# A change to a kernel

A Trainium2 kernel in Tile. Each change is traced through the code before it is run; then its result is given, and at the end why.

## The inputs

From the reference program:

~~~python
D_MODEL = 1024
BATCH = 1
SEQ = 128
DEPTH = 2
DEC_BATCH = 1
DEC_SEQ = 512
PAST_LEN = 128
GRID_W = 64
N_MOD = 9
D_FF = 2816
EPS = 1e-6
POOL_GROUPS = 4
POOL_GW = 64
POOL_W = POOL_GROUPS * POOL_GW
POOL_WINDOWS = (2, 4, 8, 16)
SGU_GROUPS = 4
SGU_GW = 64
SGU_W = SGU_GROUPS * SGU_GW
CHUNK = 128
MLA_HEADS = 8
QK_NOPE = 64
QK_ROPE = 32
V_HEAD = 64
Q_LORA = 256
KV_LORA = 128
MLA_W = MLA_HEADS * V_HEAD
ROPE_THETA = 10000.0
Q_BLOCK = 128
CONV_W = 256
CONV_K = 3
N_BRANCH = 4
IN_WIDTHS = (POOL_W, SGU_W, SGU_W, Q_LORA, KV_LORA, QK_ROPE, CONV_W, CONV_W, CONV_W)
IN_SPLITS = tuple(int(v) for v in np.cumsum(IN_WIDTHS)[:-1])
D_IN = int(sum(IN_WIDTHS))
kernel_name = 'hybrid_diffusion_parallel_mixer_step'
_drawn_inputs = setup_inputs
def setup_inputs(seed: int = 0) -> dict:
    key = jax.random.key(seed)
    ks = iter(jax.random.split(key, 40))
    def nrm(shape, scale):
        return jax.random.normal(next(ks), shape, jnp.float32) * scale
    def gain(shape):
        return 1.0 + nrm(shape, 0.02)
    D, L = D_MODEL, DEPTH
    return {
        'x_prompt': nrm((BATCH, SEQ, D), 1.0),
        'x_sample': nrm((DEC_BATCH, DEC_SEQ, D), 1.0),
        'cache_ckv': nrm((DEC_BATCH, DEPTH, PAST_LEN, KV_LORA), 1.0),
        'cache_krope': nrm((DEC_BATCH, DEPTH, PAST_LEN, QK_ROPE), 1.0),
        'c': nrm((DEC_BATCH, D), 1.0),
        'c_ctx': nrm((D,), 1.0),
        'w_mod': nrm((L, D, N_MOD * D), 0.5 * D ** -0.5),
        'b_mod': nrm((L, N_MOD * D), 0.01),
        'g_pre': gain((L, 3, D)),
        'g_post': gain((L, 3, D)),
        'w_ffn_gu': nrm((L, 2, D, 2 * D_FF), D ** -0.5),
        'w_ffn_dn': nrm((L, 2, D_FF, D), D_FF ** -0.5),
        'w_in': nrm((L, D, D_IN), D ** -0.5),
        'w_pool': nrm((L, POOL_GROUPS, POOL_GW, POOL_GW), POOL_GW ** -0.5),
        'pool_scale': gain((L, POOL_W)),
        'g_sgu': gain((L, SGU_W)),
        'w_sgu': nrm((L, SGU_GROUPS, CHUNK, CHUNK), CHUNK ** -0.5),
        'b_sgu': 1.0 + nrm((L, SGU_GROUPS, CHUNK), 0.01),
        'g_q': gain((L, Q_LORA)),
        'w_uq': nrm((L, Q_LORA, MLA_HEADS * (QK_NOPE + QK_ROPE)), Q_LORA ** -0.5),
        'g_kv': gain((L, KV_LORA)),
        'w_ukv': nrm((L, KV_LORA, MLA_HEADS * (QK_NOPE + V_HEAD)), KV_LORA ** -0.5),
        'conv_w': nrm((L, CONV_K, CONV_W), CONV_K ** -0.5),
        'w_br_pool': nrm((L, POOL_W, D), POOL_W ** -0.5),
        'w_br_sgu': nrm((L, SGU_W, D), SGU_W ** -0.5),
        'w_br_mla': nrm((L, MLA_W, D), MLA_W ** -0.5),
        'w_br_conv': nrm((L, CONV_W, D), CONV_W ** -0.5),
        'w_gate': nrm((L, D, N_BRANCH * D), D ** -0.5),
        'b_gate': nrm((L, N_BRANCH * D), 0.01),
        'w_o': nrm((L, D, D), D ** -0.5),
    }
def setup_inputs(seed=0):
    import zlib
    import numpy as np
    out = dict(_drawn_inputs(seed))
    spreads = {}
    factors = {'cache_ckv': 8.0,
     'cache_krope': 8.0,
     'b_mod': 2.977,
     'g_post': 5.329,
     'pool_scale': 8.0,
     'g_sgu': 8.0,
     'b_sgu': 8.0,
     'g_q': 8.0,
     'g_kv': 2.87,
     'b_gate': 8.0}
    for name, (base, spread) in spreads.items():
        noise = np.random.default_rng([zlib.crc32(name.encode()), seed]).standard_normal(out[name].shape)
        drawn = base * np.exp(spread * noise) if base else spread * noise
        out[name] = __import__('jax').numpy.asarray(drawn.astype(out[name].dtype))
    for name, factor in factors.items():
        out[name] = (out[name] * factor).astype(out[name].dtype)
    return out
~~~

## The kernel

This version passes the check below. Parts that the changes do not touch are left out, as marked.

~~~python
from contextlib import ExitStack
import numpy as np
import concourse.bass as bass
import concourse.tile as tile
from concourse import mybir
from concourse.masks import make_identity
F32 = mybir.dt.float32
F32R = mybir.dt.float32r
BF16 = mybir.dt.bfloat16
I32 = mybir.dt.int32
AF = mybir.ActivationFunctionType
ALU = mybir.AluOpType
AX = mybir.AxisListType
P = 128
DEPTH = 2
D = 1024
KC = 8
# ... lines 18 to 27 left out
PADW = 672
PO, SO = 8, 152
PTW = 5 * 256 + P
WN = 4 * NK + 2 * 1152 + 2 * PTW + T
Z_KV, Z_KR, Z_CQ, Z_ZP, Z_T, Z_C, Z_SQ = 0, T, 2 * T, 4 * T, 4 * T + 2 * PADW, 4 * T + 5 * PADW, 4 * T + 7 * PADW
LN2 = 0.6931471805599453
C_BMOD, C_GPRE, C_GPOST, C_BGATE = 0, 72, 96, 120
C_PSC, C_GSGU, C_GQ, C_GKV, C_CONV = 152, 154, 156, 158, 159
C_N = 165
IN_UNITS = ("ckv", "kr", "cq0", "cq1", "zp0", "zp1", "zc0", "zx0", "zb0",
            "zc1", "zx1", "zb1", "u0", "u1")
class Task:
    def __init__(self, name, fn, units=(), side=0, gen=(None, 0), lo="v"):
        self.name, self.fn, self.units, self.side, self.gen, self.lo = name, fn, units, side, gen, lo
class Kernel:
    def __init__(self, tc, ctx, a):
        self.tc, self.nc, self.ctx, self.a = tc, tc.nc, ctx, a
        self.n = 0
    def nm(self, s):
        self.n += 1
        return f"{s}_{self.n}"
    def setup(self):
        tc, nc, ctx, a = self.tc, self.nc, self.ctx, self.a
        pool = lambda name, bufs, **kw: ctx.enter_context(tc.tile_pool(name=name, bufs=bufs, **kw))
        self.const = pool("const", 1)
        self.slots = pool("slots", 1)
        self.wp = pool("wp", 3)
        self.tp = pool("tp", 4)
# ... lines 56 to 67 left out
        self.par, self.mod, self.co = [], [], []
        for l in range(DEPTH):
            pt = c.tile([P, C_N], F32, name=f"par{l}")
            nc.scalar.dma_start(pt, a["params"][l])
            self.par.append(pt)
            self.mod.append(c.tile([P, 72, 2], F32, name=f"mod{l}"))
            self.co.append(c.tile([P, 6, KC, 2], F32, name=f"co{l}"))
        self.bg = c.tile([P, DEPTH, 32], F32, name="bg")
        for l in range(DEPTH):
            nc.vector.tensor_scalar_mul(self.bg[:, l, :], self.par[l][:, C_BGATE:C_BGATE + 32], 0.5)
        self.d_sc = self.dram.tile([P, 2, D], F32, name="d_sc")
        self.d_x = self.dram.tile([P, KC, T], F32, name="d_x")
        self.d_acc = self.dram.tile([KC, P, T], F32, name="d_acc")
    def ps(self):
        return self.psum.tile([P, 2, 512], F32, tag="ps", name=self.nm("ps"))
    def t3(self):
        return self.tp.tile([P, HW], F32, tag="t3", name=self.nm("t3"), bufs=5)
    def t6(self):
        return self.tp.tile([P, T], F32, tag="t6", name=self.nm("t6"), bufs=4)
    def s6(self):
        return self.tp.tile([P, T], F32, tag="s6", name=self.nm("s6"), bufs=3)
    def slot(self, s, dt):
        return self.slots.tile([P, KC, T], dt, tag=s, name=self.nm("slot" + s))
    def unit_tile(self, small, w, dt, tag):
        if small:
            return self.sp.tile([P, 256], dt, tag="s" + tag, name=self.nm("s" + tag),
                                bufs=2 if tag == "raw" else 3)[:, :w]
        return self.wp.tile([P, 1024], dt, tag=tag, name=self.nm(tag))[:, :w]
    def advance(self, small, upto):
        nc = self.nc
        st = self.streams[small]
        plan = st["plan"]
        n = st["limit"]
        if small and self.sp is None:
            return
        while st["split"] < min(n, upto):
            while st["dma"] < min(n, st["split"] + (2 if small else 3)):
                ap = plan[st["dma"]][0]
                r = self.unit_tile(small, ap.shape[-1], F32, "raw")
                nc.sync.dma_start(r, ap)
                st["raw"].append(r)
                st["dma"] += 1
            r = st["raw"].pop(0)
            w = r.shape[-1]
            h = self.unit_tile(small, w, F32R, "wh")
            lo = self.unit_tile(small, w, F32R, "wl")
            self.split(h, lo, r, nc.gpsimd if plan[st["split"]][1] == "g" else nc.vector)
            st["out"].append((h, lo))
            st["split"] += 1
    def split(self, h, lo, src, eng=None):
        self.nc.scalar.copy(h, src)
        (eng or self.nc.vector).tensor_sub(lo, src, h.bitcast(F32))
    def step(self, name=None, k=0):
        for _ in range(k):
            next(self.gens[name], None)
    def run(self, tasks):
        small = lambda u: u.shape[-1] <= 256
        self.streams = [dict(plan=[(u, t.lo) for t in tasks for u in t.units if small(u) == k],
                             dma=0, split=0, get=0, raw=[], out=[]) for k in (False, True)]
        for st in self.streams:
            st["limit"] = len(st["plan"])
        self.gens = {}
        self.sp = None
        for t in tasks:
            ws = []
            for u in t.units:
                st = self.streams[small(u)]
                st["get"] += 1
                self.advance(small(u), st["get"])
                ws.append(st["out"].pop(0))
            if t.units:
                for k in (True, False):
                    self.advance(k, self.streams[k]["get"] + 2)
            self.step(*t.gen)
            t.fn(*ws)
            for _ in range(t.side):
                if self.side is not None:
                    next(self.side, None)
    def mm3(self, out, sts, mvs):
        nc = self.nc
        n = len(sts)
        for k in range(n):
            (sh, sl), (mh, ml) = sts[k], mvs[k]
            nc.tensor.matmul(out, sh, mh, start=(k == 0), stop=False)
            nc.tensor.matmul(out, sh, ml, start=False, stop=False)
            nc.tensor.matmul(out, sl, mh, start=False, stop=(k == n - 1))
    def proj(self, ps, w, nk, mv, halves=(0, 1), k0=0, first=True, last=True):
        self.projs([(ps, w)], nk, mv, halves, k0, first, last)
    def projs(self, pw, nk, mv, halves, k0=0, first=True, last=True, hook=None):
# ... lines 157 to 164 stand in the diff
                    for hf in halves:
                        nc.tensor.matmul(ps[:, hf, :HW], st[:, ws], m[:, k0 + k, hf * HW:(hf + 1) * HW],
                                         start=(first and k == 0 and i == 0),
                                         stop=(last and k == nk - 1 and i == 2))
    def rsqrt(self, y, src, v, tmp, scale, v2=lambda t: t):
        nc = self.nc
        k = LN2 * 2.0 ** -23
        nc.scalar.activation(v2(v), src, AF.Identity, bias=self.eps[:], scale=scale)
        nc.scalar.activation(tmp, v.bitcast(I32), AF.Exp, bias=self.rsb[:, 1:2], scale=-k)
        nc.scalar.activation(y, v.bitcast(I32), AF.Exp, bias=self.rsb[:, 0:1], scale=-0.5 * k)
        nc.vector.scalar_tensor_tensor(tmp, tmp, -0.5, v, op0=ALU.mult, op1=ALU.mult)
        nc.vector.scalar_tensor_tensor(y, tmp, 1.5 + 1.67e-4, y, op0=ALU.add, op1=ALU.mult)
        nc.vector.scalar_tensor_tensor(tmp, y, -0.5, v, op0=ALU.mult, op1=ALU.mult)
        nc.vector.tensor_mul(tmp, tmp, y)
        nc.vector.scalar_tensor_tensor(y, tmp, 1.5, y, op0=ALU.add, op1=ALU.mult)
    def rms_r(self, y, ssq, scale):
        nc = self.nc
        n = ssq.shape[-1]
        ps = self.ps()
        for i in range(n // HW):
            nc.tensor.matmul(ps[:, i, :HW], self.ones, ssq[:, i * HW:(i + 1) * HW], start=True, stop=True)
        if n == HW:
            self.rsqrt(y, ps[:, 0, :HW], self.t3(), self.t3(), scale)
        else:
            self.rsqrt(y, ps[:, :, :HW], self.t6(), self.t6(), scale,
                       lambda t: t.rearrange("p (a b) -> p a b", a=2))
    def cond_silu(self):
        nc, a = self.nc, self.a
        sc = self.fp.tile([P, 2, D], F32, tag="sc", name=self.nm("sc"))
        self.sc = sc
# ... lines 195 to 208 stand in the diff
        loads = []
        def load(i):
            if i < len(todo):
                l, s, c = todo[i]
                wm = self.fp.tile([P, D], F32, tag="wm", name=self.nm("wm"), bufs=bufs)
                nc.sync.dma_start(wm, a["w_mod"][l, s * KC + c])
                loads.append(wm)
        for i in range(bufs - 1):
            load(i)
        yield
        for i, (l, s, c) in enumerate(todo):
            load(i + bufs - 1)
            wm = loads.pop(0)
            ch = s * KC + c
            for j in range(2):
                junk = self.fp.tile([P, D], BF16, tag="junk", name=self.nm("junk"), bufs=1)
# ... lines 225 to 247 stand in the diff
        nc = self.nc
        s = slice(hf * HW, (hf + 1) * HW)
        if post is not None:
            l, st = post
            ge = self.co[l][:, 3 + st]
            r1 = self.R[:, s]
            self.rms_r(r1, self.ssq[:, s], 0.25 / D)
            yield
        acc = self.acc[:, s]
        loc = lambda b, e: slice(b - hf * HW, e - hf * HW)
        late = nxt = None
# ... lines 259 to 264 left out
        if post is not None:
            nxt = scaled(self.f, 0, r1)
        for c in range(KC):
            q = nxt
            if post is not None:
                nxt = scaled(self.f, c + 1, r1)
                for (b, e, cd) in self.segs(hf):
                    nc.vector.scalar_tensor_tensor(self.x[:, c, b:e], q[:, loc(b, e)],
                                                   ge[:, c, cd:cd + 1], self.x[:, c, b:e],
                                                   op0=ALU.mult, op1=ALU.add)
            if out is not None:
                nc.sync.dma_start(out[:, c, s], self.x[:, c, s])
            if pre is not None:
                q = acc if c == 0 else (q if q is not None else self.t3())
                nc.scalar.activation(q, self.x[:, c, s], AF.Square)
                if late is not None:
                    nc.vector.tensor_add(acc, acc, late)
                late = q if c else None
            yield
        if pre is None:
            return
        nc.vector.tensor_add(acc, acc, late)
        l, st = pre
        r2 = self.R[:, s]
        self.rms_r(r2, acc, 1.0 / D)
        yield
        if self.hn is None:
            self.hn = (self.slot(self.hs[0], F32R), self.slot(self.hs[1], F32R))
        late = None
        nxt = scaled(self.x, 0, r2)
        for c in range(KC + 1):
            if c < KC:
                h = nxt
                nxt = scaled(self.x, c + 1, r2)
                for (b, e, cd) in self.segs(hf):
                    nc.scalar.activation(h[:, loc(b, e)], h[:, loc(b, e)], AF.Identity,
                                         bias=self.mod[l][:, 3 * st * KC + c, cd:cd + 1],
                                         scale=self.co[l][:, st, c, cd:cd + 1])
                nc.scalar.copy(self.hn[0][:, c, s], h)
            if late is not None:
                k, hk = late
                nc.vector.tensor_sub(self.hn[1][:, k, s], hk, self.hn[0][:, k, s].bitcast(F32))
            late = (c, h) if c < KC else None
            yield
    def evac_branch(self, ps, c, hf, prev):
        nc = self.nc
        s = slice(hf * HW, (hf + 1) * HW)
        if prev:
# ... lines 313 to 321 left out
    def boundary(self, prev, cur, post, pre):
        tasks = []
        def begin():
            prev["tail_begin"]()
            self.ssq, self.acc, self.R = self.s6(), self.s6(), self.s6()
            self.hn = prev["hn"]() if prev["hn"] is not None else None
            for hf in (0, 1):
                self.gens[hf] = self.chain(hf, post, pre, self.a["y"] if pre is None else None)
        def switch():
            prev["end"]()
            if pre is not None:
                self.h = self.hn
                cur["switch"]()
        def finish():
            for _ in self.gens[0]:
                pass
            if cur is not None:
                cur["begin"]()
        fst, snd = 1, 0
        tasks.append(Task("b_begin", begin))
        tail = prev["tail"]
        for mk in tail:
            tasks.append(mk(fst))
        steps = (0, 1, 2, 2, 2, 1, 1, 0, 1, 3, 3, 3) if len(tail) == 12 else (0, 1, 2, 2, 2, 2, 0, 4)
        for mk, n in zip(tail, steps):
            t = mk(snd)
            t.gen = (fst, n)
            tasks.append(t)
        tasks.append(Task("b_switch", switch, gen=(fst, 99)))
        if cur is None:
            tasks.append(Task("b_fin", finish))
            return tasks
        tasks.append(cur["pair"](fst, snd))
        steps = (2, 2, 2, 2, 0, 1, 4, 4) if len(cur["head"]) == 10 else (2, 2, 2, 2, 0, 4)
        for mk, n in zip(cur["head"][2:], steps):
            t = mk(fst)
            t.gen = (snd, n)
            tasks.append(t)
        tasks.append(Task("b_fin", finish))
        for mk in cur["head"]:
            t = mk(snd)
            t.side = cur["side"]
            tasks.append(t)
        return tasks
    def ffn(self, l, st, mod_todo, first=False):
        a, nc = self.a, self.nc
        wg = a["w_gu"][2 * l + st // 2]
        wd = a["w_dn"][2 * l + st // 2]
        S = {}
        def begin():
            self.ph = ExitStack()
            self.fp = self.ph.enter_context(self.tc.tile_pool(name=self.nm("ffn"), bufs=1))
            self.side = None
            if mod_todo:
                self.cond_silu()
                self.side = self.mods(mod_todo)
            S["act"] = None
        def end():
            if self.side is not None:
                for _ in self.side:
                    pass
            self.side = None
            self.ph.close()
        def gate_out(jj, ps, halves):
            t = S["t", jj, halves] = self.t6()
            for v, p in self.views(t, ps, halves):
                nc.scalar.activation(v, p, AF.Tanh, scale=0.5)
                nc.vector.scalar_tensor_tensor(v, v, 1.0, p, op0=ALU.add, op1=ALU.mult)
        def up_out(jj, ps, halves):
            t = S["t", jj, halves]
            for v, p in self.views(t, ps, halves):
                nc.vector.tensor_mul(v, v, p)
            s = slice(halves[0] * HW, (halves[-1] + 1) * HW)
            self.split(S["act"][0][:, jj, s], S["act"][1][:, jj, s], t[:, s])
        def new_act(j):
            if S.get("part") != j:
                S["part"] = j
                S["act"] = [self.fp.tile([P, max(PARTS), T], F32R, tag=f"act{i}", name=self.nm("act"))
                            for i in range(2)]
        def gate(j, jj, halves, side=0):
            def fn(w):
# ... lines 403 to 406 left out
                gate_out(jj, ps, halves)
            return Task("gate", fn, (wg[j, 0],), side)
        def up(j, jj, halves, side=0):
            def fn(w):
                ps = self.ps()
                self.proj(ps, w, KC, self.h, halves)
                up_out(jj, ps, halves)
            return Task("up", fn, (wg[j, 1],), side)
        def pair(hf, snd):
# ... lines 416 to 422 stand in the diff
        nhead = 0 if first else 5
        head = []
        for j in range(nhead):
            head.append(lambda hf, j=j: gate(j, j, (hf,)))
# ... lines 427 to 439 stand in the diff
        for part, nj in enumerate(PARTS):
            for jj in range(nj):
                j = j0 + jj
# ... lines 443 to 449 stand in the diff
                break
            for c in range(KC):
                def dn(w, c=c, part=part, nj=nj):
                    if c == 0 and part == 0:
                        self.f = self.slot(self.fs, F32)
                    ps = self.ps()
# ... lines 456 to 461 left out
                mid.append(Task("down", dn, (wd[c][:, j0 * P:(j0 + nj) * P],), 1))
            j0 += nj
        def dn2(c, hf):
# ... lines 465 to 468 left out
            return Task("down2", fn, (wd[c][:, j0 * P:NJ * P],))
        tail += [lambda hf, c=c: dn2(c, hf) for c in range(KC)]
        return head, pair, mid, tail, begin, end
# ... lines 472 to 474 left out
        hf = halves[0]
        return [(t[:, hf * HW:(hf + 1) * HW], ps[:, hf, :HW])]
    def mixer(self, l):
        a, nc = self.a, self.nc
        par = self.par[l]
# ... lines 480 to 483 left out
        def switch():
            self.ph = ExitStack()
            M["p"] = self.ph.enter_context(self.tc.tile_pool(name=self.nm("mix"), bufs=1))
            self.sp = M["p"]
            self.streams[True]["limit"] = len(self.streams[True]["plan"]) * (l + 1) // DEPTH
            M["Z"] = M["p"].tile([P, WN], F32, tag="W", name=self.nm("Z"))
        def begin():
            pool.dma_start(self.d_x, self.x)
            sa = M["A"] = self.slots.tile([P, KC * T], F32, tag=self.xs, name=self.nm("sa"))
            M["cs"] = sa[:, KC * T - T:]
            pool.dma_start(M["cs"], a["rope"])
            M["att"] = sa[:, 2 * T + P:6 * T + P].rearrange("p (a t) -> p a t", a=4)
            sb = self.slots.tile([P, KC * T], F32R, tag=self.fs, name=self.nm("sb"))
            M["sb"] = sb
            M["cqn"] = [sb[:, i * 2 * T:(i + 1) * 2 * T].rearrange("p (a t) -> p a t", a=2) for i in range(2)]
            o = 4 * T
            M["ckvT"] = [sb[:, o + i * NK:o + (i + 1) * NK] for i in range(2)]
            for b in (0, 3):
                M["br", b] = [M["p"].tile([P, 2, T], F32R, tag=f"br{b}{i}", name=self.nm("br")) for i in range(2)]
            M["ck"], M["kr"] = sa[:, 0:NK], sa[:, NK:2 * NK]
            pool.dma_start(M["ck"][:, TP:TP + 128], a["c_ckv"][l])
            pool.dma_start(M["kr"][64:96, TP:TP + 128], a["c_kr"][l])
        def raw_out(name, o, ps, hf):
# ... lines 507 to 509 left out
            sq = {"ckv": 0, "cq0": T, "cq1": T}.get(name)
            if sq is not None:
# ... lines 512 to 517 left out
                    act.activation(d, ps[:, hf, :HW], AF.Square)
        def in_raw(name, o, hf):
            def fn(w):
                ps = self.ps()
                self.proj(ps, w, KC, self.h, (hf,))
                raw_out(name, o, ps, hf)
            return Task("in_" + name, fn, (iu[name],))
# ... lines 525 to 531 stand in the diff
        def padded(buf, hf):
            if hf == 0:
                return ((slice(PO, PO + TP), slice(0, TP)), (slice(SO, SO + HW - TP), slice(TP, HW)))
            return ((slice(SO + HW - TP, SO + TS), slice(0, HW)),)
        def pads(x):
            pool.memset(x[:, 0:PO], 0.0)
            pool.memset(x[:, PO + TP:SO], 0.0)
# ... lines 539 to 541 left out
        def in_zp(cc, hf):
# ... lines 543 to 550 left out
            return Task("in_zp", fn, (iu[f"zp{cc}"],))
# ... lines 552 to 555 left out
        def norm_kv():
            Z = M["Z"]
            ck = M["ck"]
            r = self.t6()
            self.rms_r(r, Z[:, Z_SQ:Z_SQ + T], 1.0 / 128)
            for d, b, e in ((0, 0, TP), (TP + 128, TP, T)):
                dve.scalar_tensor_tensor(ck[:, d:d + e - b], Z[:, Z_KV + b:Z_KV + e], par[:, C_GKV:C_GKV + 1],
                                         r[:, b:e], op0=ALU.mult, op1=ALU.mult)
            self.split(M["ckvT"][0], M["ckvT"][1], ck)
# ... lines 565 to 568 left out
        def norm_q():
            Z = M["Z"]
            r = self.t6()
            self.rms_r(r, Z[:, Z_SQ + T:Z_SQ + 2 * T], 1.0 / 256)
            for i in range(2):
                n = self.t6()
                dve.scalar_tensor_tensor(n, Z[:, Z_CQ + i * T:Z_CQ + (i + 1) * T], par[:, C_GQ + i:C_GQ + i + 1],
                                         r, op0=ALU.mult, op1=ALU.mult)
                self.split(M["cqn"][0][:, i, :], M["cqn"][1][:, i, :], n)
        def rope(dst, src, segs):
            t1, t2 = self.t6(), self.t6()
            cs = M["cs"]
            if len(src.shape) == 3:
# ... lines 582 to 588 left out
        def pooling(cc):
# ... lines 590 to 599 left out
            lo, hi = PO, PADW - PO
            dve.tensor_mul(ic[0:64, lo:hi], s1[0:64, lo:hi], ic[0:64, lo:hi])
            dve.tensor_mul(ic[64:128, lo:hi], s2[64:128, lo:hi], ic[64:128, lo:hi])
            t = self.t6()
            for o, b, n in ((PO, 0, TP), (SO, TP, TS)):
                dve.tensor_sub(t[:, b:b + n], ic[:, o:o + n], x[:, o:o + n])
            self.split(M["br", 0][0][:, cc, :], M["br", 0][1][:, cc, :], t)
        def pool_out(cc):
            def fn(w):
# ... lines 609 to 611 left out
                t = self.t6()
                dve.tensor_scalar_mul(two(t), ps[:, :, :HW], par[:, C_PSC + cc:C_PSC + cc + 1])
                self.split(d[0][:, 0, :], d[1][:, 0, :], t)
            return Task("pool_out", fn, (a["w_pool"][l],))
        def conv_buf(i):
            return M["Z"][:, Z_C + i * PADW:Z_C + (i + 1) * PADW]
        def in_zc(cc, hf):
            def fn(w):
                hs = (0, 1) if hf is None else (hf,)
# ... lines 621 to 625 left out
            return Task("in_zc", fn, (iu[f"zc{cc}"],))
        def in_zx(cc, hf):
            def fn(w):
                hs = (0, 1) if hf is None else (hf,)
# ... lines 630 to 640 left out
                lo, hi = PO, PADW - PO
# ... lines 642 to 830 left out
        mid = [conv_out(0), Task("pooling", lambda: pooling(0)), Task("norm_kv", norm_kv), in_zc(1, None),
# ... lines 832 to 843 left out
        for n, (hp, e, part) in enumerate(steps):
# ... lines 845 to 848 left out
            if nxt:
                mid.append(a_score(*nxt))
                if nxt[2] == 1 and nxt[1] == 1 and nxt[0] < 3:
                    mid.append(a_k(nxt[0] + 1))
            mid += f[1:]
            mid.append(a_pv(hp, e, part))
            if nxt and nxt[2] == 1 and n + 2 < len(steps):
                mid.append(a_q(*steps[n + 2][:2]))
            if e == 1 and part == 1 and hp < 3:
                mid.append(a_v(hp + 1))
# ... lines 859 to 862 left out
        def att_end():
            W = M["p"].tile([P, WN], F32R, tag="W", name=self.nm("W"))
# ... lines 865 to 867 left out
            for i in range(4):
                self.split(M["br", 2][0][:, i, :], M["br", 2][1][:, i, :], M["att"][:, i, :])
        def in_v(w0, w1):
            A = M["A"]
            v = A[:, 2 * T:2 * T + 1280]
            st = self.tp.tile([P, 4, 8], F32, tag="st", name=self.nm("st"), bufs=1)
            for tl0, n in ((0, 4), (4, 1)):
                ps = self.ps()
                pv = ps.rearrange("p a (b c) -> p (a b) c", c=256)
                for i in range(n):
                    s = slice((tl0 + i) * P, (tl0 + i + 1) * P)
                    ws = [(w[0][:, k * 256:(k + 1) * 256], w[1][:, k * 256:(k + 1) * 256])
                          for w in (w0, w1) for k in range(4)]
                    self.mm3(pv[:, i, :], [(self.h[0][:, k, s], self.h[1][:, k, s]) for k in range(KC)], ws)
# ... lines 882 to 888 left out
            self.split(M["vn"][0], M["vn"][1], v)
        def sgu(w):
            wh, wl = w
            bt = self.t3()[:, :256].rearrange("p (a b) -> p a b", a=2)
            for g in range(4):
                pool.dma_start(bt[64 * (g % 2):64 * (g % 2) + 64, g // 2, :],
                               a["b_sgu"][l, g].partition_broadcast(64))
            vh, vl = M["vn"]
            b = M["A"][:, 4 * T:6 * T]
            p1 = self.ps()
            pv1 = p1.rearrange("p a (b c) -> p (a b) c", c=256)
            for cc in range(2):
                p0 = self.ps()
                pv0 = p0.rearrange("p a (b c) -> p (a b) c", c=256)
                ws = slice(cc * 256, (cc + 1) * 256)
                for i in range(5):
                    o = pv0[:, i, :] if i < 4 else pv1[:, cc, :]
                    vs = slice(i * 256 + cc * P, i * 256 + (cc + 1) * P)
                    self.mm3(o, [(vh[:, vs], vl[:, vs])], [(wh[:, ws], wl[:, ws])])
                for e in range(2):
                    r = slice(64 * e, 64 * e + 64)
                    gs = par[r, C_GSGU + cc:C_GSGU + cc + 1]
                    for src, t0, n in ((pv0[r, 0:4, e * P:(e + 1) * P], 0, 4),
                                       (pv1[r, cc:cc + 1, e * P:(e + 1) * P], 4, 1)):
                        dst = b[r, cc * T + t0 * P:cc * T + (t0 + n) * P].rearrange("p (a b) -> p a b", a=n)
                        dve.scalar_tensor_tensor(dst, src, gs, bt[r, cc:cc + 1, :].to_broadcast([64, n, P]),
                                                 op0=ALU.mult, op1=ALU.add)
            M["br", 1] = [M["p"].tile([P, 2, T], F32R, tag=f"br0{i}", name=self.nm("br")) for i in range(2)]
            for cc in range(2):
                s = slice(cc * T, (cc + 1) * T)
                dve.tensor_mul(b[:, s], b[:, s], M["A"][:, s])
                self.split(M["br", 1][0][:, cc, :], M["br", 1][1][:, cc, :], b[:, s])
        def merge_begin():
            M["mh"] = [self.slot(self.xs, F32R), self.slot(self.fs, F32R)]
            M["acc"] = {}
            load_acc(0)
            load_acc(1)
        mid.append(Task("att_end", att_end))
        mid += [Task("in_u", lambda w: in_u(w, 0), (iu["u0"],)), Task("in_u", lambda w: in_u(w, 1), (iu["u1"],))]
        mid.append(Task("in_v", in_v, (a["w_v"][l, 0], a["w_v"][l, 1])))
        mid.append(gate(0, 1))
        mid.append(Task("sgu", sgu, (a["w_sgu"][l],)))
        mid.append(gate(0, 2))
        mid.append(Task("merge_begin", merge_begin))
        mid += [branch(0, 1), branch(0, 2)]
        for c in range(1, KC):
            mid += [gate(c, 1), branch(c, 1), gate(c, 2), branch(c, 2)]
# ... lines 936 to 941 left out
        def w_o(c, hf):
# ... lines 943 to 946 left out
            return Task("w_o", fn, (a["w_o"][l, c],))
        tail = [lambda hf, c=c: w_o(c, hf) for c in range(KC)]
        def end():
            self.sp = None
            self.ph.close()
        return dict(head=head, pair=pair, mid=mid, tail=tail, switch=switch, begin=begin, tail_begin=tail_begin,
                    end=end, M=M)
    def build(self):
        nc, a = self.nc, self.a
        self.setup()
        self.xs, self.fs, self.hs = "A", "B", ("C", "D")
        self.x = self.slot("A", F32)
# ... lines 959 to 998 stand in the diff
        nop = lambda: None
        tasks = [Task("start", start)]
        prev = None
        for l in range(DEPTH):
            for st in range(3):
                if st == 1:
                    m = self.mixer(l)
                    cur = dict(head=m["head"], pair=m["pair"], mid=m["mid"], tail=m["tail"], switch=m["switch"], begin=m["begin"],
                               tail_begin=m["tail_begin"], side=0, end=m["end"], hn=lambda m=m: m["M"]["mh"])
                else:
# ... lines 1009 to 1017 stand in the diff
        tasks += self.boundary(prev, None, pl, None)
        self.run(tasks)
def body(tc, a):
    with ExitStack() as ctx:
        with tc.manual_schedule():
            Kernel(tc, ctx, a).build()
def _rope_table():
    f32 = np.float32
    rows = TS // 64
    r = np.repeat(np.arange(rows), 64).astype(f32)
    col = np.tile(np.arange(64), rows).astype(f32)
    freqs = (f32(10000.0) ** (-(f32(2.0) * np.arange(8, dtype=f32)) / f32(16))).astype(f32)
    ang = np.stack([r[:, None] * freqs, col[:, None] * freqs], axis=1).astype(f32)
    cos, sin = np.cos(ang).astype(f32), np.sin(ang).astype(f32)
    t = np.zeros((P, T), f32)
# ... lines 1033 to 1039 left out
def _icnt_table():
    t = np.zeros((2, P, PADW), np.float32)
    for g, w in enumerate((2, 4, 8, 16)):
        for o, n in ((PO, TP), (SO, TS)):
            i = np.arange(n)
            cnt = np.clip(i + w - w // 2, 0, n) - np.clip(i - w // 2, 0, n)
            t[g // 2, (g % 2) * 64:(g % 2) * 64 + 64, o:o + n] = (1.0 / cnt).astype(np.float32)
    return t
def _swap32(w):
    return np.concatenate([w[..., 8:16], w[..., 0:8], w[..., 24:32], w[..., 16:24]], axis=-1)
def _units(w, m=P):
    k, n = w.shape
    return w.reshape(k // P, P, n // m, m).transpose(2, 1, 0, 3).reshape(n // m, P, k // P * m)
def _feat(v):
    return v.reshape(-1, P).T
def layout(i):
    i = {k: np.asarray(v) for k, v in i.items()}
    c = np.ascontiguousarray
    o = {}
# ... lines 1059 to 1064 stand in the diff
         _feat(i["pool_scale"][l]), _feat(i["g_sgu"][l]), _feat(i["g_q"][l]), _feat(i["g_kv"][l]),
         _feat(i["conv_w"][l])], axis=1) for l in range(DEPTH)])
    gu = i["w_ffn_gu"].reshape(DEPTH * 2, KC, P, 2, NJ, P)
    o["w_gu"] = gu.transpose(0, 4, 3, 2, 1, 5).reshape(DEPTH * 2, NJ, 2, P, KC * P)
    o["w_dn"] = np.stack([_units(i["w_ffn_dn"][l, s]) for l in range(DEPTH) for s in range(2)])
    w_in = i["w_in"]
    cols = {"zp0": 0, "zp1": 128, "u0": 256, "u1": 384, "cq0": 768, "cq1": 896, "ckv": 1024,
            "zb0": 1184, "zb1": 1312, "zc0": 1440, "zc1": 1568, "zx0": 1696, "zx1": 1824}
    ins = []
    for l in range(DEPTH):
        us = []
        for n in IN_UNITS:
            if n == "kr":
                w = w_in[l][:, 1152:1184]
                w = np.concatenate([np.zeros((D, 64), np.float32), w, _swap32(w)], axis=1)
            else:
                w = w_in[l][:, cols[n]:cols[n] + P]
            us.append(_units(w)[0])
        ins.append(np.stack(us))
    o["w_in"] = np.stack(ins)
    o["w_v"] = np.stack([_units(w_in[l][:, 512:768], 256)[0].reshape(P, 2, 1024).transpose(1, 0, 2)
                         for l in range(DEPTH)])
    pl = np.zeros((DEPTH, P, 2, P), np.float32)
# ... lines 1088 to 1094 left out
    uq = np.concatenate([uq, _swap32(uq[..., 64:96])], axis=-1)
    uq = uq.reshape(DEPTH, 2, P, 4, 2, P).transpose(0, 3, 2, 4, 1, 5).reshape(DEPTH, 4, P, 512)
    ukv = i["w_ukv"].reshape(DEPTH, P, 4, 2, 2, 64).transpose(0, 2, 1, 4, 3, 5).reshape(DEPTH, 4, P, 256)
    o["w_att"] = np.concatenate([uq, ukv], axis=-1)
    o["w_gate"] = np.stack([_units(i["w_gate"][l]).reshape(4, KC, P, KC * P) for l in range(DEPTH)])
    br = np.concatenate([i["w_br_pool"], i["w_br_conv"], i["w_br_sgu"], i["w_br_mla"]], axis=1)
    o["w_br"] = np.stack([_units(br[l]) for l in range(DEPTH)])
    o["w_o"] = np.stack([_units(i["w_o"][l]) for l in range(DEPTH)])
# ... lines 1103 to 1108 left out
def kernel(**inputs):
# ... lines 1110 to 1113 left out
    for name, v in layout(inputs).items():
        arrays["in_" + name] = v
        aps[name] = nc.dram_tensor("in_" + name, v.shape, mybir.dt.from_np(v.dtype), kind="ExternalInput").ap()
    for name, shape in OUTS.items():
        aps[name] = nc.dram_tensor("out_" + name, shape, F32, kind="ExternalOutput").ap()
# ... lines 1119 to 1121 left out
    y = r["out_y"].transpose(1, 0, 2).reshape(D, T).T
    return (np.ascontiguousarray(y[:TP][None]), np.ascontiguousarray(y[TP:][None]),
            np.ascontiguousarray(r["out_s_ckv"].transpose(0, 2, 1)[None]),
            np.ascontiguousarray(r["out_s_kr"].transpose(0, 2, 1)[None]))
~~~

## The check

Each version is built for the chip and then run in the instruction-level simulator with its race detector on. The run must end, and the outputs must be finite and agree with the reference within bounds. A version can fail by a data race, a semaphore race, a deadlock, NaN or inf, wrong values, a read of memory that it has not written, or a refusal by the build. The simulator fills memory that was never written with NaN and refuses most reads of bytes that still belong to an earlier tile. Tile gives a tile its slot at its first write; tiles of one tag take their slots in the order in which the code first writes them, while other ready work may be reordered; a deadlock over slots is found when the kernel is built.

## Change 1, to the kernel above

~~~diff
--- before.py
+++ after.py
@@ -157,8 +157,8 @@
         mh, ml = mv
         nc = self.nc
         for k in range(nk):
-            if hook is not None and k == nk // 2:
-                hook()
+            if hook is not None:
+                hook(k)
             ws = slice(k * P, (k + 1) * P)
             for ps, (wh, wl) in pw:
                 for i, (st, m) in enumerate(((wh, mh), (wl, mh), (wh, ml))):
@@ -195,14 +195,14 @@
         if self.sc_ready:
             nc.sync.dma_start(sc, self.d_sc)
             return
+        nc.sync.dma_start(sc, a["cond"].partition_broadcast(P))
         for j in range(2):
-            nc.sync.dma_start(sc[:, j, :], a["cond"][j].partition_broadcast(P))
-        th = self.fp.tile([P, 2 * D], F32, tag="th", name="th", bufs=1)
-        th = th.rearrange("p (a b) -> p a b", a=2)
-        for j in range(2):
-            nc.scalar.activation(th[:, j, :], sc[:, j, :], AF.Tanh, scale=0.5)
-            nc.vector.scalar_tensor_tensor(sc[:, j, :], th[:, j, :], 1.0, sc[:, j, :], op0=ALU.add, op1=ALU.mult)
-        nc.gpsimd.dma_start(self.d_sc, sc)
+            for i in range(2):
+                s = sc[:, j, i * 512:(i + 1) * 512]
+                t = self.t6()[:, :512]
+                nc.scalar.activation(t, s, AF.Tanh, scale=0.5)
+                nc.vector.scalar_tensor_tensor(s, t, 1.0, s, op0=ALU.add, op1=ALU.mult)
+        nc.sync.dma_start(self.d_sc, sc)
         self.sc_ready = True
     def mods(self, todo, bufs=2):
         nc, a = self.nc, self.a
@@ -225,23 +225,24 @@
                 nc.vector.tensor_tensor_reduce(
                     junk, wm, self.sc[:, j, :], 0.5, self.par[l][:, C_BMOD + ch:C_BMOD + ch + 1],
                     ALU.mult, ALU.add, self.mod[l][:, ch, j:j + 1])
-            if s % 3 == 1:
-                self.pre_gain(l, s, c, c + 1)
-            elif s % 3 == 2 and c == KC - 1:
-                self.post_gain(l, s)
+            if c == KC - 1:
+                self.section_done(l, s)
             yield
-    def pre_gain(self, l, s, c, e):
-        st = s // 3
-        for j in range(2):
-            self.nc.vector.scalar_tensor_tensor(
-                self.co[l][:, st, c:e, j], self.mod[l][:, s * KC + c:s * KC + e, j], 1.0,
-                self.par[l][:, C_GPRE + st * KC + c:C_GPRE + st * KC + e], op0=ALU.add, op1=ALU.mult)
-    def post_gain(self, l, s):
-        st = s // 3
-        for j in range(2):
-            self.nc.vector.scalar_tensor_tensor(
-                self.co[l][:, 3 + st, :, j], self.mod[l][:, s * KC:(s + 1) * KC, j], 0.5 if st == 1 else 0.25,
-                self.par[l][:, C_GPOST + st * KC:C_GPOST + (st + 1) * KC], op0=ALU.mult, op1=ALU.mult)
+    def section_done(self, l, s):
+        nc = self.nc
+        which, st = s % 3, s // 3
+        m = self.mod[l][:, s * KC:(s + 1) * KC, :]
+        if which == 1:
+            g = self.par[l][:, C_GPRE + st * KC:C_GPRE + (st + 1) * KC]
+            for j in range(2):
+                nc.vector.scalar_tensor_tensor(self.co[l][:, st, :, j], m[:, :, j], 1.0, g,
+                                               op0=ALU.add, op1=ALU.mult)
+        elif which == 2:
+            g = self.par[l][:, C_GPOST + st * KC:C_GPOST + (st + 1) * KC]
+            for j in range(2):
+                nc.vector.scalar_tensor_tensor(self.co[l][:, 3 + st, :, j], m[:, :, j],
+                                               0.5 if st == 1 else 0.25, g,
+                                               op0=ALU.mult, op1=ALU.mult)
     def segs(self, hf):
         return ((0, TP, 0), (TP, HW, 1)) if hf == 0 else ((HW, T, 1),)
     def chain(self, hf, post=None, pre=None, out=None):
@@ -416,7 +417,7 @@
             def fn(w0, w1):
                 new_act(0)
                 p0, p1 = self.ps(), self.ps()
-                self.projs([(p0, w0), (p1, w1)], KC, self.h, (hf,), hook=lambda: self.step(snd, 1))
+                self.projs([(p0, w0), (p1, w1)], KC, self.h, (hf,), hook=lambda k: self.step(snd, k == KC // 2))
                 gate_out(0, p0, (hf,))
                 up_out(0, p1, (hf,))
             return Task("pair", fn, (wg[0, 0], wg[0, 1]))
@@ -427,13 +428,17 @@
             head.append(lambda hf, j=j: up(j, j, (hf,)))
         mid = []
         if first:
-            def pair_fn(w0, w1):
+            def first_fn(*ws):
+                p = [self.ps() for _ in ws]
+                self.projs(list(zip(p, ws)), KC, self.h, (0, 1), hook=self.first_hook)
+                self.st.close()
+                begin()
                 new_act(0)
-                p0, p1 = self.ps(), self.ps()
-                self.projs([(p0, w0), (p1, w1)], KC, self.h, (0, 1))
-                gate_out(0, p0, (0, 1))
-                up_out(0, p1, (0, 1))
-            mid.append(Task("pair", pair_fn, (wg[0, 0], wg[0, 1])))
+                gate_out(0, p[0], (0, 1))
+                up_out(0, p[1], (0, 1))
+                gate_out(1, p[2], (0, 1))
+            mid.append(Task("first", first_fn, (wg[0, 0], wg[0, 1], wg[1, 0])))
+            mid.append(up(1, 1, (0, 1), 1))
         tail = []
         ntail = 2
         j0 = 0
@@ -443,7 +448,7 @@
                 if j >= NJ - ntail:
                     tail.append(lambda hf, j=j, jj=jj: gate(j, jj, (hf,)))
                     tail.append(lambda hf, j=j, jj=jj: up(j, jj, (hf,)))
-                elif j >= max(nhead, 1):
+                elif j >= (2 if first else nhead):
                     mid.append(gate(j, jj, (0, 1), 1))
                     mid.append(up(j, jj, (0, 1), 1))
             if part == len(PARTS) - 1:
@@ -525,7 +530,7 @@
         def pair(hf, snd):
             def fn(w0, w1):
                 p0, p1 = self.ps(), self.ps()
-                self.projs([(p0, w0), (p1, w1)], KC, self.h, (hf,), hook=lambda: self.step(snd, 1))
+                self.projs([(p0, w0), (p1, w1)], KC, self.h, (hf,), hook=lambda k: self.step(snd, k == KC // 2))
                 raw_out("ckv", Z_KV, p0, hf)
                 raw_out("kr", Z_KR, p1, hf)
             return Task("pair", fn, (iu["ckv"], iu["kr"]))
@@ -959,40 +964,59 @@
         self.sc_ready = False
         self.side = None
         def start():
-            ph = ExitStack()
-            self.fp = ph.enter_context(self.tc.tile_pool(name="st", bufs=1))
-            self.cond_silu()
+            self.st = ExitStack()
+            sp = self.fp = self.st.enter_context(self.tc.tile_pool(name="st", bufs=1))
+            cf = sp.tile([P, KC, 2], F32, name="cf")
+            nc.sync.dma_start(cf, a["cond_f"])
             for c in range(KC):
-                nc.scalar.dma_start(self.x[:, c, :], a["x"][:, c, :])
-            mods = self.mods([(0, s, c) for c in range(KC) for s in (1, 0)], 8)
-            next(mods)
-            self.advance(False, 0)
+                nc.sync.dma_start(self.x[:, c, :], a["x"][:, c, :])
+            loads = []
+            def load(c):
+                for s in (1, 0):
+                    wm = sp.tile([P, KC, P], F32, tag="wm", name=self.nm("wm"), bufs=8)
+                    nc.sync.dma_start(wm, a["w_mod0"][s * KC + c].rearrange("p (k m) -> p k m", m=P))
+                    loads.append(wm)
+            for c in range(3):
+                load(c)
+            th = sp.tile([P, KC, 2], F32, name="th")
+            nc.scalar.activation(th, cf, AF.Tanh, scale=0.5)
+            nc.vector.tensor_scalar(th, th, 1.0, 0.5, op0=ALU.add, op1=ALU.mult)
+            nc.vector.tensor_mul(cf, cf, th)
+            b1 = sp.tile([P, KC], F32, name="b1")
+            nc.vector.tensor_scalar_add(b1, self.par[0][:, C_BMOD + KC:C_BMOD + 2 * KC], 1.0)
             acc, r = self.s6(), self.s6()
-            late = None
             for c in range(KC):
                 q = acc if c == 0 else self.t6()
                 nc.scalar.activation(q, self.x[:, c, :], AF.Square)
                 if c:
-                    nc.gpsimd.tensor_add(acc, acc, q)
-            for _ in range(4):
-                next(mods)
+                    nc.vector.tensor_add(acc, acc, q)
             self.rms_r(r, acc, 1.0 / D)
             self.h = (self.slot("C", F32R), self.slot("D", F32R))
-            for c in range(KC):
+            pm = self.ps()
+            def mod(c):
+                for i in range(2):
+                    wm = loads.pop(0)
+                    for k in range(KC):
+                        nc.tensor.matmul(pm[:, 0, 4 * c + 2 * i:4 * c + 2 * i + 2], wm[:, k, :], cf[:, k, :],
+                                         start=(k == 0), stop=(k == KC - 1))
+                nc.vector.tensor_scalar(self.co[0][:, 0, c, :], pm[:, 0, 4 * c:4 * c + 2], b1[:, c:c + 1],
+                                        self.par[0][:, C_GPRE + c:C_GPRE + c + 1], op0=ALU.add, op1=ALU.mult)
+                nc.vector.tensor_scalar_add(self.mod[0][:, c, :], pm[:, 0, 4 * c + 2:4 * c + 4],
+                                            self.par[0][:, C_BMOD + c:C_BMOD + c + 1])
                 h = self.t6()
                 nc.gpsimd.tensor_mul(h, self.x[:, c, :], r)
-                if c >= 2:
-                    next(mods)
-                    next(mods)
                 for b, e, cd in ((0, TP, 0), (TP, T, 1)):
                     nc.scalar.activation(h[:, b:e], h[:, b:e], AF.Identity, bias=self.mod[0][:, c, cd:cd + 1],
                                          scale=self.co[0][:, 0, c, cd:cd + 1])
                 self.split(self.h[0][:, c, :], self.h[1][:, c, :], h)
-                if c == 2:
-                    self.advance(False, 2)
-            for _ in mods:
-                pass
-            ph.close()
+            def hook(k):
+                if k + 4 < KC:
+                    load(k + 4)
+                if k + 1 < KC:
+                    mod(k + 1)
+            load(3)
+            mod(0)
+            self.first_hook = hook
         sec = lambda l, r: [(l, s, c) for s in r for c in range(KC)]
         todo = {(0, 0): sec(0, range(2, 8)), (0, 2): sec(0, (8,)) + sec(1, range(0, 5)), (1, 0): sec(1, range(5, 9)),
                 (1, 2): []}
@@ -1009,9 +1033,7 @@
                     head, pair, mid, tail, begin, end = self.ffn(l, st, todo[l, st], prev is None)
                     cur = dict(head=head, pair=pair, mid=mid, tail=tail, switch=begin, begin=nop, tail_begin=nop, end=end, side=1,
                                hn=None)
-                if prev is None:
-                    tasks.append(Task("begin", cur["switch"]))
-                else:
+                if prev is not None:
                     tasks += self.boundary(prev, cur, pl, (l, st))
                 tasks += cur["mid"]
                 prev, pl = cur, (l, st)
@@ -1059,6 +1081,8 @@
     x = np.concatenate([i["x_prompt"][0], i["x_sample"][0]], axis=0)
     o["x"] = x.T.reshape(KC, P, T).transpose(1, 0, 2)
     o["cond"] = np.stack([i["c_ctx"], i["c"][0]])
+    o["cond_f"] = np.stack([_feat(v) for v in o["cond"]], axis=-1)
+    o["w_mod0"] = _units(i["w_mod"][0][:, :2 * D])
     o["w_mod"] = i["w_mod"].transpose(0, 2, 1).reshape(DEPTH, 72, P, D)
     o["params"] = np.stack([np.concatenate(
         [_feat(i["b_mod"][l]), _feat(i["g_pre"][l]), _feat(i["g_post"][l]), _feat(i["b_gate"][l]),
~~~

### Trace

**Step 1. Hunks, in the diff's order.**
- `projs`: `hook(k)` now runs at every k, before that k's matmuls.
- `cond_silu`: one broadcast DMA into `sc` [P,2,D]; tag `th` gives way to four `t6` scratch tiles; the `d_sc` store moves to sync.
- `mods`: `section_done` replaces `pre_gain`/`post_gain`, on `self.co`.
- ffn `pair`: the hook takes k and steps when `k == KC // 2`.
- `first_fn`: three units, three `ps` tiles, `first_hook`, then `self.st.close()` and `begin()`. `up(1,1)` follows.
- The mid loop starts at j = 2 when `first`. The mixer `pair` hook takes k.
- `start`: tiles `cf`, `th`, `b1` and tag `wm` with bufs 8; matmuls into `pm`; `mod(c)` writes `co`, `mod` and `self.h`.
- Task `begin` is removed; `layout` gains `cond_f` and `w_mod0`.

**Step 2. Layout and values.** `_units(w_mod[0][:, :2D])` gives [16, P, 1024], block n being columns nP to (n+1)P and row k·P+p at [p, k]. `load(c)` appends s=1 and then s=0. In `mod(c)`, i=0 is therefore the scale, columns 4c and 4c+1, and i=1 the shift, columns 4c+2 and 4c+3. `b1` holds bias+1, so `co` = (pm + b + 1)·g, as `section_done` has it for `which == 1`. `cf` is multiplied by 0.5(tanh(c/2)+1), which is silu in full; the side path keeps the factor 0.5 in `tensor_tensor_reduce`. Sections 2 to 8 of layer 0 stay in `todo`. The values agree.

**Step 3. Is `pm` corrupted by `start` clearing a whole bank?** Each pair of columns finishes its eight matmuls before the next `start=(k == 0)`. The skill's PSUM page says `first_mm` clears written-bits and not data, so finished columns keep their values. The `p` tiles are other tiles in other banks. VectorE reads of `pm` and later PE writes share a bank within one tensor, and Tile serializes those. At 4 KiB a tile PSUM holds four: `pm` and three `p` fit if the unseen pool has four buffers, with the `rms_r` tile already released.

**Step 4. The `wm` ring.** Three loads and `load(3)` fill eight slots. `hook(0)` does `load(4)`, reusing the slots of c=0, whose readers are in `mod(0)`, called earlier. `hook(1)` does `load(5)`, reusing c=1, read in `hook(0)`. `hook(3)` does `load(7)`; `hook(6)` does `mod(7)`; `hook(7)` does nothing. The ring closes on itself.

**Step 5. Is `self.h` written before its read?** `hook(k)` issues `mod(k+1)` before the matmuls of k, and those read column k, written by `mod(k)`. Column 7 is written in `hook(6)`. The order of definition is right. It does mean that the matmuls of k ≥ 1 depend on ScalarE and GpSimd work, and those of k ≥ 4 on sync work too, that is issued inside `first_fn`.

**Step 6. What does `run` issue before `t.fn(*ws)` for task `first`?** `wg[0,0]`, `wg[0,1]` and `wg[1,0]` are 1024 wide, so they use the large stream. `get` goes 1, 2, 3 and each `advance` splits one unit. `self.wp = pool("wp", 3)`, so the tags `raw`, `wh` and `wl` have three slots each. After three gets all three `wh` and all three `wl` slots hold units 1 to 3, not yet read. Then `self.advance(k, self.streams[k]["get"] + 2)` asks for five.
- split=3: raw DMAs go out up to 6; unit 4 is split, so `self.nc.scalar.copy(h, src)` needs the `wh` slot of unit 1.
- split=4: raw DMA 7 is issued and needs the raw slot of unit 4, which is free only after the split of unit 4; unit 5 is split after that.

**Step 7. When is the `wh` slot of unit 1 free?** `projs` loops k outside `pw`, so `w0` is read at every k up to 7. The k=7 matmuls need `self.h[0][:, 7, :]`, made in `hook(6)` by `nc.scalar.activation(h[:, b:e], ...)` and the `scalar.copy` of `split`. Both come after the copy of unit 4 in ScalarE's program order. The Trainium skill's PSUM page calls ScalarE's queue strict FIFO. If the program order is kept, the copy waits for the k=7 matmuls, they wait for `mod(7)`, and `mod(7)` stands behind the copy.

**Step 8. A second cycle on sync?** Raw DMA 7 is issued before `load(4)` to `load(7)` on the same queue. It waits for the split of unit 4, which waits for the k=7 matmuls, which need the weights of `load(7)`. That is the same knot through another queue.

**Step 9. Can the order be changed to escape it?** `body` builds inside `tc.manual_schedule()`, and the kernel staggers its work by hand (`late`, `nxt`), which suits an engine order taken from the code. A scheduler that lets ready ScalarE and sync work pass a tile waiting for a slot would escape both cycles: the copies of units 4 and 5 are needed only by later tasks. How far this mode reorders is not shown in the printed lines.

**Step 10. Did the old code have the same wait harmlessly?** The old `pair` had two units and also split up to four, so its unit 4 waited for unit 1 as well. Its matmuls read a `self.h` finished in `start`, and the later hooks step the other half's chain, which those matmuls do not read. Nothing behind the blocked copy was needed, so that wait resolved. In the new version the producers of `self.h` stand behind it.

**Step 11. Remaining places.** `self.st.close()` follows the last use of `wm`, and `begin()` then sets `self.fp` before `new_act(0)`. `S["t", 1, (0, 1)]` is written by `gate_out(1, ...)` before `up(1, 1)`. `cond_silu`'s four `t6` tiles are each read at once. The `st` pool holds 32 KiB of `wm` and small tiles, less than the former sum with `sc`, `th` and `junk`. The two-scalar `tensor_scalar` takes two fp32 [P,1] operands and one PSUM input, which is legal.

**Step 12. Weighing.** Values, PSUM and lifetimes hold. The one fault is the lookahead of two units past a task that already owns all three weight slots, while that task's own hook supplies its moving operand. With engine order as coded, the expected end is a slot deadlock found at the build; only free reordering would let the version pass.

Verdict before the run: it deadlocks (chance of passing: 23 in 100).

### Result

The version deadlocked.

~~~text
DeadlockException: Deadlock detected!
Tile t6_58_439 (needed by I-440, InstTensorTensor from kernel.py::1007) is waiting for a slot of tag 't6' of pool 'tp' (bufs=4); all of that tag's slots are held by t6_48_259, t6_51_305, t6_54_351, t6_57_397.
Tile wh_38_224 (needed by I-226, InstTensorCopy from kernel.py::118) is waiting for a slot of tag 'wh' of pool 'wp' (bufs=3); all of that tag's slots are held by wh_29_206, wh_32_212, wh_35_218.
Tile raw_40_228 (needed by I-229, InstDMACopy from kernel.py::107) is waiting for a slot of tag 'raw' of pool 'wp' (bufs=3); all of that tag's slots are held by raw_31_210, raw_34_216, raw_37_222.
If the tiles on a line above must be live at the same time, raise bufs= for their tag or give some of them another tag.
  line 1143, in kernel: with tile.TileContext(nc) as tc:
~~~

## Trying a fix

Steps 6 to 8 found it. `wh_38` is unit 4, its holders are units 1 to 3, and `raw_40` is raw DMA 7. The `t6_58` line is `mod(5)`: tiles of `mod(1)` to `mod(4)` wait behind I-226. The lookahead must stop at three until `projs` is coded.

~~~diff
--- before.py
+++ after.py
@@ -432,4 +432,5 @@
                 p = [self.ps() for _ in ws]
                 self.projs(list(zip(p, ws)), KC, self.h, (0, 1), hook=self.first_hook)
+                self.streams[False]["limit"] = len(self.streams[False]["plan"])
                 self.st.close()
                 begin()
@@ -1018,4 +1019,5 @@
             mod(0)
             self.first_hook = hook
+            self.streams[False]["limit"] = 3
         sec = lambda l, r: [(l, s, c) for s in r for c in range(KC)]
         todo = {(0, 0): sec(0, range(2, 8)), (0, 2): sec(0, (8,)) + sec(1, range(0, 5)), (1, 0): sec(1, range(5, 9)),
~~~

With the limit at 3, no copy of unit 4 and no raw DMA past unit 3 precedes the hooks, so `mod(1)` to `mod(7)` and `load(4)` to `load(7)` can finish. `up(1,1)` then asks for unit 4 with the full limit restored, and its slots wait only for matmuls already coded. The main risk is a second fault hidden so far, such as PSUM slots in the unseen pool or numerical bounds; the traced values agree. Chance of passing: 86 in 100.

The patched version passed the check.

The run confirms that the build, the simulator and the comparison pass with `"limit"` held at 3 until after `projs`; the patched version was not run on a chip. This is a cure. It gives up prefetch: "must stop at three" is true of the splits only, since raw loads 4 to 6 need only slots freed by the first three splits. In the forecast, "wait only for matmuls" leaves out the `raw` slots, which wait for splits.

## Why change 1 failed

The rule that decides the case is that the coded ScalarE order is kept under `tc.manual_schedule()`, so a copy that waits for a slot holds back every ScalarE instruction coded after it. The message does not state this rule. It shows the outcome: the `t6` tiles of `mod(1)` to `mod(4)` are still held, so the work that would free them did not pass the waiting copy. The `tensor_sub` of unit 4 on VectorE waits for that copy too and is coded before the same `mod` calls, so VectorE's coded order closes the same knot. The slot arithmetic comes from the code. In the passing kernel the same lookahead stood before `pair_fn`, but `start` had already finished `self.h`.

On a chip. The build stops while the instructions are being ordered, so no program exists and nothing reaches a chip.

The trace in hindsight. Steps 6 and 7 decided it, and both hold. The message confirms their counts. The `t6` line was not foreseen, but it is the same knot. Step 9 left open whether ready work may pass the blocked copy; the result settles that it did not here. Its claim that letting ScalarE and sync work pass would be enough leaves out VectorE: the writes of `co` in `mod(1)` to `mod(7)` are coded behind the `tensor_sub` of unit 4, so VectorE work would have to pass as well. Step 3 rested on an unseen PSUM buffer count, as it said; the patched version passed with the `ps` tiles unchanged. The second cycle of step 8 hangs on the same fourth split, and the patched version lacks it.

To carry over. When a task's own hook is made to produce its matmul operand, check whether a prefetch issued before that task already waits for slots the task holds, on an engine queue that the hook also needs.
